# A change to a kernel

A Trainium2 kernel in Tile. Each change is traced through the code before it is run; then its result is given, and at the end why.

## The inputs

From the reference program:

~~~python
D_MODEL = 1024
BATCH = 1
SEQ = 256
DEPTH = 2
GRID_W = 64
CTX_LEN = 256
EPS = 1e-6
NEG_INF = -1e30
POOL_GROUPS = 4
POOL_GROUP_DIM = 128
POOL_DIM = POOL_GROUPS * POOL_GROUP_DIM
POOL_WINDOWS = (2, 4, 8, 16)
HEAD_DIM = 64
N_HEADS = 8
N_KV_HEADS = 2
GQA_GROUP = N_HEADS // N_KV_HEADS
Q_DIM = N_HEADS * HEAD_DIM
KV_DIM = N_KV_HEADS * HEAD_DIM
AB_IN_DIM = POOL_DIM + Q_DIM + 2 * KV_DIM
AB_OUT_DIM = POOL_DIM + Q_DIM
WINDOW = 128
BLOCK = 128
ROPE_THETA = 10000.0
GDN_HEADS = 8
GDN_HEAD_DIM = 128
GDN_DIM = GDN_HEADS * GDN_HEAD_DIM
CONV_K = 5
CHUNK = 64
GDN_IN_DIM = 4 * GDN_DIM + 4 * GDN_HEADS
D_FF = 2816
N_EXPERTS = 8
TOP_K = 2
D_EXPERT = 3584
kernel_name = 'hybrid_pool_swa_gdn_moe_dit'
_drawn_inputs = setup_inputs
def setup_inputs(seed: int = 0) -> dict:
    key = jax.random.key(seed)
    ks = jax.random.split(key, 40)
    f32 = jnp.float32
    D = D_MODEL
    def nrm(i, shape, scale):
        return jax.random.normal(ks[i], shape, f32) * scale
    def gain(i, n):
        return 1.0 + 0.05 * jax.random.normal(ks[i], (n,), f32)
    dt = jnp.exp(jax.random.uniform(ks[27], (2, GDN_HEADS), f32, minval=math.log(1e-3), maxval=math.log(1e-1)))
    dt_bias = dt + jnp.log(-jnp.expm1(-dt))
    return {
        'x': nrm(0, (BATCH, SEQ, D), 1.0),
        'c': nrm(1, (BATCH, D), 1.0),
        'ctx': nrm(2, (BATCH, CTX_LEN, D), 1.0),
        'c_ctx': nrm(3, (D,), 1.0),
        'l0_mod_w': nrm(4, (D, 6 * D), 0.5 * D ** -0.5),
        'l0_mod_b': nrm(5, (6 * D,), 0.02),
        'l0_mix_pre': gain(6, D),
        'l0_mix_post': gain(7, D),
        'l0_ffn_pre': gain(8, D),
        'l0_ffn_post': gain(9, D),
        'l0_w_in': nrm(10, (D, AB_IN_DIM), D ** -0.5),
        'l0_pool_w': nrm(11, (POOL_GROUPS, POOL_GROUP_DIM, POOL_GROUP_DIM), POOL_GROUP_DIM ** -0.5),
        'l0_pool_scale': gain(12, POOL_DIM),
        'l0_sinks': nrm(13, (N_HEADS,), 0.5),
        'l0_w_out': nrm(14, (AB_OUT_DIM, D), AB_OUT_DIM ** -0.5),
        'l0_ffn_w1': nrm(15, (D, D_FF), D ** -0.5),
        'l0_ffn_w3': nrm(16, (D, D_FF), D ** -0.5),
        'l0_ffn_w2': nrm(17, (D_FF, D), D_FF ** -0.5),
        'l1_mod_w': nrm(18, (D, 6 * D), 0.5 * D ** -0.5),
        'l1_mod_b': nrm(19, (6 * D,), 0.02),
        'l1_mix_pre': gain(20, D),
        'l1_mix_post': gain(21, D),
        'l1_ffn_pre': gain(22, D),
        'l1_ffn_post': gain(23, D),
        'l1_w_in': nrm(24, (D, GDN_IN_DIM), D ** -0.5),
        'l1_conv_w': nrm(25, (CONV_K, 3 * GDN_DIM), CONV_K ** -0.5),
        'l1_a_log': jnp.log(jax.random.uniform(ks[26], (2, GDN_HEADS), f32, minval=1.0, maxval=16.0)),
        'l1_dt_bias': dt_bias,
        'l1_out_norm': gain(28, GDN_HEAD_DIM),
        'l1_w_out': nrm(29, (GDN_DIM, D), GDN_DIM ** -0.5),
        'l1_router': nrm(30, (D, N_EXPERTS), D ** -0.5),
        'l1_moe_w1': nrm(31, (N_EXPERTS, D, D_EXPERT), D ** -0.5),
        'l1_moe_w3': nrm(32, (N_EXPERTS, D, D_EXPERT), D ** -0.5),
        'l1_moe_w2': nrm(33, (N_EXPERTS, D_EXPERT, D), D_EXPERT ** -0.5),
    }
def setup_inputs(seed=0):
    import zlib
    import numpy as np
    out = dict(_drawn_inputs(seed))
    spreads = {}
    factors = {'l0_sinks': 8.0, 'l1_mix_post': 2.87, 'l1_ffn_post': 4.36, 'l1_out_norm': 2.668}
    for name, (base, spread) in spreads.items():
        noise = np.random.default_rng([zlib.crc32(name.encode()), seed]).standard_normal(out[name].shape)
        drawn = base * np.exp(spread * noise) if base else spread * noise
        out[name] = jnp.asarray(drawn.astype(out[name].dtype))
    for name, factor in factors.items():
        out[name] = (out[name] * factor).astype(out[name].dtype)
    return out
~~~

## The kernel

This version passes the check below. Parts that the changes do not touch are left out, as marked.

~~~python
import math
from contextlib import ExitStack
import numpy as np
import concourse.bass as bass
import concourse.tile as tile
from concourse import mybir
from concourse._compat import with_exitstack
F32 = mybir.dt.float32
F32R = mybir.dt.float32r
I32 = mybir.dt.int32
BF16 = mybir.dt.bfloat16
AF = mybir.ActivationFunctionType
OP = mybir.AluOpType
AX = mybir.AxisListType
P = 128
D = 1024
KD = D // P
SEQ = 256
# ... lines 19 to 23 left out
FE = 3584
NCH = FE // 512
# ... lines 26 to 30 left out
NSM = 4
NLEAD = 3
NW = 28
NU = 10
NR = 6
# ... lines 36 to 47 left out
def _constants():
# ... lines 49 to 65 left out
    cols, at = [], 0
    for name, a in parts.items():
# ... lines 68 to 70 left out
        cols.append(a)
    return np.concatenate(cols, 1)
def _mixer_constants():
# ... lines 74 to 90 left out
    for g, w in enumerate((2, 4, 8, 16)):
        lo = np.clip(t - w // 2, 0, SEQ)
        hi = np.clip(t + w // 2, 0, SEQ)
        rc[g] = np.float32(1.0) / (hi - lo).astype(np.float32)
# ... lines 95 to 99 left out
def _layout(i):
# ... lines 101 to 127 left out
    for h0 in range(0, NH, 2):
        for c in (1, 2, 0, 3):
            for h in (h0, h0 + 1):
                at = c * NH * HD + h * HD
                blocks.append(w[:, at:at + HD].reshape(KD, P, HD).transpose(1, 0, 2))
                if c < 3:
                    taps.append(a["l1_conv_w"][:, at:at + HD].T)
# ... lines 135 to 141 left out
    for n in ("w1", "w3"):
        w_ = a["l1_moe_" + n].reshape(NE, 2, 4, P, NCH, 512).transpose(0, 4, 1, 3, 2, 5)
        o["moe" + n[1]] = w_.reshape(NE, NCH, 2, P, 2048)
    o["moe2"] = a["l1_moe_w2"].reshape(NE, NCH, 2, 2, P, D).transpose(0, 1, 2, 4, 3, 5).reshape(NE, NCH, 2, P, 2048)
    o["w_out1"] = a["l1_w_out"].reshape(4, 2, P, D).transpose(0, 2, 1, 3).reshape(4, P, 2048)
    return {k: np.ascontiguousarray(v) for k, v in o.items()}
class Ctx:
    pass
@with_exitstack
def trunk(ctx, tc, I, out, dbg=None, stop=None):
    nc = tc.nc
    dbg = dbg or {}
    V, S, G, TE = nc.vector, nc.scalar, nc.gpsimd, nc.tensor
    PSUM = bass.MemoryType.PSUM
    cp = ctx.enter_context(tc.tile_pool(name="cp", bufs=1))
    rawp = ctx.enter_context(tc.tile_pool(name="rawp", bufs=3))
    wp = ctx.enter_context(tc.tile_pool(name="wp", bufs=3))
# ... lines 159 to 165 left out
    def f(ap):
        return ap.bitcast(F32)
# ... lines 168 to 175 left out
        at, n = _CONST_COLS[name]
# ... lines 177 to 194 left out
        modc[l] = modc_
    colm = {}
    for l in ("l0", "l1"):
        colm_ = cp.tile([P, 6, KD, 2], F32, name=f"colm_{l}")
        colm[l] = colm_
    def load(src, pool=None):
        t = (pool or rawp).tile([P, 2048], F32, tag="raw", name="raw")
# ... lines 202 to 209 stand in the diff
    def mm3w(ps, ah, al, bh, bl, start, stop):
        TE.matmul(ps, ah, bh, start=start, stop=False)
        TE.matmul(ps, al, bh, start=False, stop=False)
        TE.matmul(ps, ah, bl, start=False, stop=stop)
    def mm3(ps, ah, al, bh, bl, start, stop):
        TE.matmul(ps, ah, bh, start=start, stop=False)
        TE.matmul(ps, ah, bl, start=False, stop=False)
        TE.matmul(ps, al, bh, start=False, stop=stop)
# ... lines 218 to 226 left out
        S.activation(r, ss, AF.Ln, bias=eps, scale=scale)
        S.activation(r, r, AF.Exp, scale=-0.5)
        return r
    def prenorm_row(x_, w2):
        ss = sp.tile([P, 2], F32, tag="ss2", name="ss2")
        xn = []
        for i in range(2):
            xn_ = w2()
            S.activation(xn_, x_[:, i * 512:(i + 1) * 512], AF.Square, accum_out=ss[:, i:i + 1])
            xn.append(xn_)
# ... lines 237 to 242 left out
    def to_hT(xns, r, ab, ps_of, name):
        A, B = ab
        both_ = hp.tile([P, KD, 2, SEQ], F32R, tag="hx", name=name + "x")
        hi, lo = both_[:, :, 0], both_[:, :, 1]
        hid[name, r] = hi, lo
        wide[name, r] = both_.rearrange("p k i t -> p k (i t)")
        for k2 in range(KD // 2):
            ps = ps_of()
            hf = w2()
            for j in range(2):
# ... lines 253 to 256 left out
                c = slice(j * SEQ, (j + 1) * SEQ)
                S.activation(hf[:, c], ps[:, c], AF.Identity, bias=B[:, k, r:r + 1], scale=A[:, k, r:r + 1])
            hs = hi[:, 2 * k2:2 * k2 + 2, :]
            hf = hf.rearrange("p (k t) -> p k t", k=2)
            S.activation(hs, hf, AF.Copy)
            V.tensor_sub(lo[:, 2 * k2:2 * k2 + 2, :], hf, f(hs))
# ... lines 263 to 265 left out
    def post_begin(ps, grow, ss, w2, junk_of=None):
        junk = (junk_of or w2)()
        S.activation(junk, ps, AF.Square, accum_out=ss)
# ... lines 269 to 271 left out
    def post_end(x_, tmps, ss):
# ... lines 273 to 275 left out
        for i, tmp in enumerate(tmps):
            xs = x_[:, i * 512:(i + 1) * 512]
            V.scalar_tensor_tensor(xs, tmp, r, xs, op0=OP.mult, op1=OP.add)
    def post_residual(x_, halves, grow, w2):
        ss = sp.tile([P, 2], F32, tag="ss2", name="ss2")
        tmps = [post_begin(ps, grow[i], ss[:, i:i + 1], w2) for i, ps in enumerate(halves)]
        post_end(x_, tmps, ss)
    xt = []
    for t in range(2):
        x_ = cp.tile([P, D], F32, name=f"x{t}")
        xt.append(x_)
    hp = ctx.enter_context(tc.tile_pool(name="hp", bufs=2))
# ... lines 288 to 292 left out
    S.activation(ce, cT, AF.Exp, scale=-1.0)
    V.tensor_scalar(ce, ce, 1.0, None, op0=OP.add)
# ... lines 295 to 297 left out
    for i in range(1):
        bt_ = cw.tile([P, 512], F32, name=f"bt{i}")
        G.memset(bt_, 0.0)
        bts.append(bt_)
    glast = cp.tile([P, D], F32, name="glast")
    def hT_tiles(n=T):
        hi, lo = [], []
        for i in range(2):
            both_ = hp.tile([P, 2, KD // 2, n], F32R, tag="hx", name="hh")
            hi.append(both_[:, 0])
            lo.append(both_[:, 1])
        return ([hi[k // 4][:, k % 4, :] for k in range(KD)], [lo[k // 4][:, k % 4, :] for k in range(KD)])
    WAIT = object()
    def flow(*lanes, lead=False):
        lanes = [[g_, rate, 0.0] for g_, rate in lanes]
        head = lanes[0]
        while lanes and not (lead and head not in lanes):
            moved = False
            for lane in list(lanes):
                lane[2] += lane[1]() if callable(lane[1]) else lane[1]
                while lane[2] >= 1:
                    r = next(lane[0], None)
# ... lines 320 to 331 left out
    gq = gqs.enter_context(tc.tile_pool(name="gq", bufs=2))
    l0 = ExitStack()
    xc = l0.enter_context(tc.tile_pool(name="xc", bufs=1))
    for t in range(2, 4):
        x_ = xc.tile([P, D], F32, name=f"x{t}")
        xt.append(x_)
    sinkb = xc.tile([P, 8], F32, name="sinkb")
    pools = xc.tile([P, 4], F32, name="pools")
    for t in range(4):
        src = I["x"] if t < 2 else I["ctx"]
        nc.sync.dma_start(xt[t], src[(t % 2) * P:(t % 2 + 1) * P, :])
# ... lines 343 to 351 left out
    def mod_load(l, j, load=load):
        return [load(I[l + "_mod"][j, s]) for s in range(2)]
    def mod_begin(l, j, load=load, raws=None):
        vec = j // 2
        raws = raws or mod_load(l, j, load)
        ps = psB()
        for k in range(KD):
            g = k % 4
            TE.matmul(ps[32 * g:32 * g + 32, :], cs[:, k, :], raws[k // 4][:, g * 512:(g + 1) * 512],
# ... lines 361 to 369 left out
    def mod_end(begun_):
        l, j, pt = begun_
        vec, half = j // 2, j % 2
        if vec in (2, 5):
            post = w2()
            src = I[l + "_post"][vec // 3:vec // 3 + 1, half * 512:(half + 1) * 512]
            nc.gpsimd.dma_start(post, src.to_broadcast([P, 512]))
            for r in range(2 if l == "l0" else 1):
                key = (l, vec, r)
                dst = glast[:, half * 512:(half + 1) * 512] if key == ("l1", 5, 0) else w2()
                rows.setdefault(key, []).append(dst)
# ... lines 381 to 383 left out
        else:
# ... lines 385 to 391 left out
            if vec in (1, 4):
# ... lines 393 to 395 left out
                ks = slice(half * 4, (half + 1) * 4)
                pre_b = pre[l][:, vec // 3, ks, None].to_broadcast([P, 4, 2])
                V.scalar_tensor_tensor(AB[l, vec // 3][0][:, ks], colm[l][:, vec, ks], 1.0, pre_b,
                                       op0=OP.add, op1=OP.mult)
    def mod_chunk(l, j, load=load, raws=None):
        mod_end(mod_begin(l, j, load, raws))
    begun = []
    def mod_next(l, j, load=load):
        begun.append(mod_begin(l, j, load))
        if len(begun) > 1:
            mod_end(begun.pop(0))
    def mod_rest():
        while begun:
            mod_end(begun.pop(0))
    rawx = l0.enter_context(tc.tile_pool(name="rawx", bufs=NX))
    turn0 = [0]
    def slab0(src):
        turn0[0] += 1
        return load(src, rawp if turn0[0] % (NX + 3) < 3 else rawx)
    hh, hl = hT_tiles()
    xnf = {}
    with ExitStack() as mx:
# ... lines 418 to 420 left out
        for k in range(KD):
            ps = psA()
            for t, xn in enumerate(xns):
# ... lines 424 to 426 left out
            xT.append(xT_)
# ... lines 428 to 462 left out
        def pool_mix(g, ps):
# ... lines 464 to 468 left out
            lo, hi, w = 0, 272, 1
            for s in range(g + 1):
                nx = mp.tile([P, 2, 272], F32, tag="us", name="us", bufs=2)
                if s == 0:
                    V.tensor_add(nx[:, :, 1:272], cur[:, :, 0:271], cur[:, :, 1:272])
                    lo = 1
                else:
                    h = w // 2
                    V.tensor_add(nx[:, :, lo + h:hi - h], cur[:, :, lo:hi - 2 * h], cur[:, :, lo + 2 * h:hi])
                    lo, hi = lo + h, hi - h
# ... lines 479 to 481 left out
            dT.append(dt_)
# ... lines 483 to 490 left out
        def block(ps, w, k0, k1):
            for k in range(k0, k1):
                c = slice(k * P, (k + 1) * P)
                mm3(ps, w[0][:, c], w[1][:, c], hh[k][:, :], hl[k][:, :], k == 0, k == KD - 1)
        def project():
            w = [split_w(raw_in[:, b * 1024:(b + 1) * 1024]) for b in range(2)]
# ... lines 497 to 500 left out
            kT.append(rope(ps[0]))
# ... lines 502 to 508 left out
            vrow.append(vr)
            yield True
            for s in (2, 3, 0, 1):
                raw = slab0(I["w_in"][s])
                if s == 3:
                    nc.sync.dma_start(poolw, I["pool_w"])
                for b in range(2):
                    w = split_w(raw[:, b * 1024:(b + 1) * 1024])
# ... lines 517 to 520 left out
                    else:
                        qT.append(rope(ps))
# ... lines 523 to 532 left out
                TE.matmul(ps, poolw[:, g, :], dT[g], start=True, stop=True)
                S.activation(ch[g][:, :], ps, AF.Copy, scale=pools[:, g:g + 1])
                V.scalar_tensor_tensor(cl[g][:, :], ps, pools[:, g:g + 1], f(ch[g][:, :]),
                                       op0=OP.mult, op1=OP.subtract)
                yield True
        def softmax(qt, kv):
            lat = qt < 2
            k0 = 0 if lat else SEQ
# ... lines 541 to 550 stand in the diff
            l4 = sp.tile([P, 4], F32, tag="l4", name="l4")
            mx_ = sp.tile([P, 4, 2], F32, tag="mx", name="mx")
            for g in range(4):
                h = 4 * kv + g
                n1 = nm[:, g:g + 1]
                ps = psA()
                TE.matmul(ps[:, :nk], qT[g][r64, qt * P:(qt + 1) * P], kT[0][r64, k0:], start=True, stop=True)
# ... lines 558 to 564 left out
                S.activation(prs[g][:, :nk], ps[:, :nk], AF.Exp, bias=n1, scale=0.125, accum_out=l4[:, g:g + 1])
# ... lines 566 to 571 left out
            for g in range(4):
                if g % 2:
                    S.activation(prs[g][:, :nk], prs[g][:, :nk], AF.Copy, scale=l4[:, g:g + 1])
                else:
                    V.tensor_scalar(prs[g][:, :nk], prs[g][:, :nk], l4[:, g:g + 1], None, op0=OP.mult)
            probs[qt, kv] = prs
            yield True
        probs = {}
        def read(qt):
# ... lines 581 to 584 left out
            for kt in range(nt):
                pT = []
                for kv in range(2):
# ... lines 588 to 595 left out
                    pT.append(pT_)
# ... lines 597 to 601 left out
            for g in range(4):
                c = slice(g * P, (g + 1) * P)
                q = slice(qt * P, (qt + 1) * P)
# ... lines 605 to 616 left out
        def soon(cond, gen):
            while not cond():
                yield WAIT
            yield from gen
        def chain(*gens):
            for g_ in gens:
                yield from g_
# ... lines 624 to 637 left out
        for n in range(2):
            for t in order:
                ys[t, n] = psA() if n == 0 else psB()
            for s in range(2):
                raw = slab0(I["w_out"][n, s])
                w = [split_w(raw[:, q * 1024:(q + 1) * 1024]) for q in range(2)]
                if n == 1 and s == 1:
                    early.append(mod_load("l0", 10, slab0))
                def product(t, q, kk):
                    k = 4 * s + 2 * q + kk
                    c = slice(kk * 512, (kk + 1) * 512)
                    tt = slice(t * P, (t + 1) * P)
                    mm3w(ys[t, n], ch[k][:, tt], cl[k][:, tt], w[q][0][:, c], w[q][1][:, c], k == 0, k == KD - 1)
                if s == 0:
                    for q in range(2):
                        for kk in range(2):
                            for t in order:
                                product(t, q, kk)
                else:
                    for t in order:
                        for q in range(2):
                            for kk in range(2):
                                product(t, q, kk)
# ... lines 661 to 670 left out
    by_pow.append(True)
    def ffn(half, acc_of, up_of, load, fill=lambda s: None):
        hi, hilo = hid["f", half][0], wide["f", half]
        acc = {}
        def up(s):
            g_ = w2()
            for b in range(2):
                raw = load(I["ffn13"][2 * s + b])
                hs = w2()
                for i in range(2):
                    ps2 = up_of()
                    wh, wl = split_w(raw[:, i * 1024:(i + 1) * 1024])
                    for k in range(KD):
                        c = slice(k * P, (k + 1) * P)
                        if k < KD - 1:
                            TE.matmul(ps2, wh[:, c], hilo[:, k], start=k == 0, stop=False)
                        TE.matmul(ps2[:, 0:SEQ], wl[:, c], hi[:, k], start=False, stop=False)
                        if k == KD - 1:
                            TE.matmul(ps2, wh[:, c], hilo[:, k], start=False, stop=True)
                    h_ = hs[:, i * SEQ:(i + 1) * SEQ]
                    S.activation(h_, ps2[:, SEQ:], AF.Copy)
                    V.tensor_add(h_, h_, ps2[:, 0:SEQ])
                ps = hs
                gs = g_[:, b * SEQ:(b + 1) * SEQ]
                sg = w2()[:, :SEQ]
                if half:
                    S.activation(sg, ps[:, :SEQ], AF.Silu)
                else:
                    S.activation(sg, ps[:, :SEQ], AF.Tanh, scale=0.5)
                    V.scalar_tensor_tensor(sg, sg, 1.0, ps[:, :SEQ], op0=OP.add, op1=OP.mult)
                V.tensor_mul(gs, sg, ps[:, SEQ:])
                yield True
            gh = gq.tile([P, 512], F32R, tag="gh", name="gh")
            gl = gq.tile([P, 512], F32R, tag="gl", name="gl")
            if half:
                S.activation(gh, g_, AF.Copy)
                V.tensor_sub(gl, g_, f(gh))
            else:
                S.activation(gh, g_, AF.Copy, scale=0.5)
                V.scalar_tensor_tensor(gl, g_, 0.5, f(gh), op0=OP.mult, op1=OP.subtract)
            parts.append((gh, gl))
        def down(s):
            raw = load(I["ffn2"][s])
            gh, gl = parts.pop(0)
            if not acc:
                for t in range(2):
                    for n in range(2):
                        acc[t, n] = acc_of()
            for q in range(2):
                fb = 2 * s + q
                wh, wl = split_w(raw[:, q * 1024:(q + 1) * 1024])
                for t in range(2):
                    for n in range(2):
                        tt = slice(q * SEQ + t * P, q * SEQ + (t + 1) * P)
                        c = slice(n * 512, (n + 1) * 512)
                        mm3w(acc[t, n], gh[:, tt], gl[:, tt], wh[:, c], wl[:, c], fb == 0, fb == FFB - 1)
            yield True
        parts = []
        for s in range(FFB // 2):
            yield from up(s)
            if s:
                yield from down(s - 1)
            fill(s)
        yield from down(FFB // 2 - 1)
        accs[half] = acc
    accs = {}
    def fill(s):
# ... lines 738 to 740 left out
        if s == 1:
            for _ in to_hT([xnf[0], xnf[1]], 0, AB["l0", 1], psB, "f"):
                pass
        if mods:
            mod_next(*mods.pop(0), slab0)
# ... lines 746 to 748 left out
    for _ in to_hT([xnf[2], xnf[3]], 1, AB["l0", 1], psB, "f"):
        pass
    begun.append(mod_begin("l0", 10, raws=early.pop()))
    post_end(xt[1], [tmps[1, 0], tmps[1, 1]], sss[1])
    def stream_hT(half, ps_of):
# ... lines 754 to 757 left out
        for t in range(2):
            xns.append(prenorm_row(xt[2 * half + t], w2))
            yield True
        yield from to_hT(xns, half, AB["l1", 0], ps_of, "j")
        ready_hT.append(half)
    ready_hT = []
    def until(cond):
        while not cond():
            yield WAIT
    def both(*gens):
        gens = list(gens)
        while gens:
            for g_ in list(gens):
                if next(g_, None) is None:
                    gens.remove(g_)
            yield True
    def after(*gens):
        for g_ in gens:
            yield from g_
    flow((ffn(1, psA, psB, slab0, fill), 1))
    down = ffn(0, psB, psA, load)
    flow((stream_hT(1, psA), 1), (down, R0), lead=True)
# ... lines 780 to 782 left out
    up = l1.enter_context(tc.tile_pool(name="up", bufs=NU, reuse_waits="tile", side="right"))
# ... lines 784 to 788 left out
    def u2():
        return up.tile([P, 512], F32, tag="u2", name="u2")
# ... lines 791 to 801 left out
    V.tensor_scalar(onorm, onorm, 0.5, None, op0=OP.mult)
# ... lines 803 to 805 left out
    raw = rawp.tile([P, 2048], F32, tag="raw", name="raw")
# ... lines 807 to 815 left out
    def col(i):
        return slice(i * P, (i + 1) * P)
    def decays(half):
        jh, jl = hid["j", half]
        ps = psA()
# ... lines 821 to 826 left out
        ps = psA()
# ... lines 828 to 840 left out
        S.activation(sgn, sgn, AF.Exp, scale=-1.0)
        S.activation(sgn, sgn, AF.Ln, bias=1.0)
# ... lines 843 to 849 left out
        ps = psA()
# ... lines 851 to 869 left out
    def blocks(p_, c, half, ps_of):
        jh, jl = hid["j", half]
        raw = load(I["w_qkvz"][p_, c])
        ps = ps_of()
        for h in range(2):
            wh, wl = split_w(raw[:, h * 1024:(h + 1) * 1024])
# ... lines 876 to 880 left out
        for ps in blocks(p_, c, half, ps_of):
# ... lines 882 to 894 left out
        S.activation(th, o, AF.Tanh, scale=0.5)
        V.scalar_tensor_tensor(o, th, 1.0, o, op0=OP.add, op1=OP.mult)
        ps = ps_of()
# ... lines 898 to 909 left out
        ps = ps_of()
# ... lines 911 to 915 left out
        active, at = [], 0
# ... lines 917 to 973 left out
        ps = psA()
# ... lines 975 to 980 left out
    def scores(u):
        g = decay[u.half]
        h0 = 2 * u.p
        u.P, u.QK = [], []
        for t in range(2):
# ... lines 986 to 994 left out
            def masked(dst, op):
                for d in range(2):
                    sg = 1 - 2 * d
# ... lines 998 to 1008 left out
            kk = psA()
# ... lines 1010 to 1013 left out
    def read_scores(u):
        for t in range(2):
            kk = psA()
# ... lines 1017 to 1021 left out
    def eliminate(us):
# ... lines 1023 to 1034 left out
        Y = w2()
# ... lines 1036 to 1054 left out
    def inverse(u, t):
        Pt = u.P[t].rearrange("p (s i) -> p s i", s=4)
        Ye = u2()
        for d in range(2):
            src = u.Y[t][d]
            src = (src[:, :, ::-1] if d == 0 else src)[:, :, None, :].to_broadcast([P, 2, 8, 16])
# ... lines 1061 to 1065 left out
        ps = psA()
# ... lines 1067 to 1071 left out
        ps = mm_heads(lambda i: Po[:, col(i)], lambda i: X[:, col(i)])
# ... lines 1073 to 1081 left out
        ps = psA()
        for i in range(4):
            TE.transpose(ps[:, col(i)], H[:, col(i)], ident)
        a, b = slice(0, 64), slice(64, 128)
# ... lines 1086 to 1090 left out
        ps = psA()
# ... lines 1092 to 1098 left out
        ps = psA()
# ... lines 1100 to 1107 left out
    def scan(u):
# ... lines 1109 to 1115 left out
        for step in range(2):
# ... lines 1117 to 1120 left out
            else:
                ps = mm_heads(lambda i: u.kT[:, ht(*tile_(i))], lambda i: st[:, col(i)])
                r = u2()
                for i in range(4):
                    h, t = tile_(i)
                    V.scalar_tensor_tensor(r[:, col(i)], ps[:, col(i)], g.neg_eg[:, i // 2, t, h0 + h:h0 + h + 1],
                                           u.vr[:, ht(h, t)], op0=OP.mult, op1=OP.add)
                rv = lambda i: r[:, col(i)]
                yield True
            ps = mm_heads(lambda i: Ti[tile_(i)[1]][:, col(i)], rv)
            last = lat and step == 1
            if not last:
                vs = u2()
                for d in range(2):
                    s = slice(256 * d, 256 * d + 256)
# ... lines 1136 to 1138 left out
            if lat:
                y = u2()
                S.activation(y, ps, AF.Copy)
                ps4 = mm_heads(lambda i: u.qT[:, ht(*tile_(i))], lambda i: st[:, col(i)])
                yield True
                ps5 = mm_heads(lambda i: u.QK[tt[i // 2]][:, col(i)], lambda i: y[:, col(i)])
                for d in range(2):
                    ot = u.o[:, 256 * tt[d]:256 * tt[d] + 256]
                    src = ps5[:, 256 * d:256 * d + 256]
                    if step == 0:
                        S.activation(ot, src, AF.Copy)
                    else:
                        V.tensor_add(ot, ot, src)
                    for h in range(2):
                        V.scalar_tensor_tensor(ot[:, col(h)], ps4[:, col(2 * d + h)], g.eg[:, d, tt[d], h0 + h:h0 + h + 1],
                                               ot[:, col(h)], op0=OP.mult, op1=OP.add)
            if not last:
                if step == 0:
                    ps = psA()
                    for i in range(4):
                        TE.transpose(ps[:, col(i)], u.kT[:, col(i)], ident)
                    kr = u2()
                    S.activation(kr, ps, AF.Copy)
                ps3 = mm_heads(lambda i: kr[:, ht(*tile_(i))], lambda i: vs[:, col(i)])
# ... lines 1163 to 1165 left out
                else:
                    for i in range(4):
                        h, t = tile_(i)
                        V.scalar_tensor_tensor(sn[:, col(i)], st[:, col(i)], g.cd[:, i // 2, t, h0 + h:h0 + h + 1],
                                               ps3[:, col(i)], op0=OP.mult, op1=OP.add)
# ... lines 1171 to 1174 left out
    def gated(u):
# ... lines 1176 to 1181 left out
        if not yhl:
            both_ = hp.tile([P, 2, KD, SEQ], F32R, tag="hx", name="yh")
            yhl.extend(both_[:, i] for i in range(2))
        yh, yl = yhl
        yield True
        on = u2()
        ps = psA()
        for t in range(2):
            for h in range(2):
                i = 2 * t + h
                S.activation(on[:, col(i)], u.o[:, col(i)], AF.Copy, scale=ss[:, i:i + 1])
                TE.transpose(ps[:, ht(h, t)], on[:, col(i)], ident)
        y = u2()
        V.scalar_tensor_tensor(y, ps, onorm, u.gate, op0=OP.mult, op1=OP.mult)
        hs = yh[:, 2 * u.p:2 * u.p + 2, :].rearrange("p k t -> p (k t)")
        S.activation(hs, y, AF.Copy)
        V.tensor_sub(yl[:, 2 * u.p:2 * u.p + 2, :].rearrange("p k t -> p (k t)"), y, f(hs))
# ... lines 1199 to 1229 left out
    def quad(i, half):
        us = []
        for p_ in (2 * i, 2 * i + 1):
# ... lines 1233 to 1237 left out
            us.append(u)
# ... lines 1239 to 1245 left out
    def pipe(gens):
        yield from staggered(gens, LAG)
        ended.append(True)
# ... lines 1249 to 1257 left out
    r1[0].home = dict(k=g2("gh"), P=g2("gl"), QK=x2)
    r1[1].home = dict(k=g2("gh"), P=x2, QK=x2 if NP > 5 else w2)
# ... lines 1260 to 1266 left out
        at = 2 * "kvqg".index(part[0])
# ... lines 1268 to 1270 left out
    def turned_logits(ps, src, first, last):
        tr = psA()
        for j in range(4):
            TE.transpose(tr[:, col(j)], src[:, col(j)], ident)
# ... lines 1275 to 1277 left out
        for j in range(4):
            TE.matmul(ps[:, 0:NE], T_[:, col(j)], rgain[:, (0 if first else 4) + j, :], start=first and j == 0,
                      stop=last and j == 3)
    def old_logits():
        V.tensor_mul(rgain, router, A1[:, :, 0:1].to_broadcast([P, KD, NE]))
        ps = psA()
# ... lines 1284 to 1287 left out
        for t in range(2):
            ps = psB()
            for n in range(2):
                for _ in turned_logits(ps, xt[t][:, n * 512:(n + 1) * 512], n == 0, n == 1):
                    pass
                yield True
            V.tensor_copy(lgold[:, t], ps[:, 0:NE])
    def output():
# ... lines 1296 to 1301 left out
        for s in range(4):
            yield from until(lambda: (r0 + r1)[s].step >= 5)
            raw = load(I["w_out1"][s])
            w = [split_w(raw[:, q * 1024:(q + 1) * 1024]) for q in range(2)]
            def product(t, n, q):
                k = 2 * s + q
                c = slice(n * 512, (n + 1) * 512)
                mm3w(acc[t, n], yhl[0][:, k, col(t)], yhl[1][:, k, col(t)], w[q][0][:, c], w[q][1][:, c],
# ... lines 1310 to 1322 left out
    flow((after(front(q0, lambda: True), back(q0), back(q1), back(r0), back(r1)), lambda: (RC, RC2)[0 in decay]),
# ... lines 1324 to 1326 left out
         (after(down, stream_hT(0, psB), decays(0)), RD),
# ... lines 1328 to 1332 left out
        return
    rw2 = ctx.enter_context(tc.tile_pool(name="rw2", bufs=NR, reuse_waits="tile", side="right"))
    turn = [0]
    spare = {}
    def slab(src):
        turn[0] += 1
        if turn[0] in spare:
# ... lines 1340 to 1351 stand in the diff
    raws0 = [slab(I[n][0, 0, 0]) for n in ("moe1", "moe3")]
    ready = [split_w(raws0[0][:, 0:1024])]
    grow = rows["l1", 2, 0]
    y = [Ctx(), Ctx()]
    def gained(t, n):
        S.activation(y[t].junk[n], acc[t, n], AF.Square, accum_out=y[t].ss[:, n:n + 1])
        V.tensor_mul(y[t].tmp[n], acc[t, n], grow[n])
# ... lines 1359 to 1364 left out
        V.scalar_tensor_tensor(xs, y[t].tmp[n], y[t].r2, xs, op0=OP.mult, op1=OP.add)
# ... lines 1366 to 1379 left out
    for n in range(2):
        next(a.turned[n])
    next(a.turned[0], None)
# ... lines 1383 to 1387 left out
    ready.append(split_w(raws0[1][:, 0:1024]))
    next(b.turned[0])
    next(a.turned[1], None)
    next(b.turned[1])
    squares(0)
    for n in range(2):
        next(b.turned[n], None)
# ... lines 1395 to 1399 left out
    mo = ctx.enter_context(tc.tile_pool(name="mo", bufs=1, reuse_waits="tile"))
    tm = ctx.enter_context(tc.tile_pool(name="tm", bufs=4, reuse_waits="tile"))
    def m2():
        return tm.tile([P, 512], F32, tag="m2", name="m2")
    lg = mo.tile([P, 2, NE], F32, name="lg")
    yacc = []
    xnh = mo.tile([P, 2, D], F32R, name="xnh")
    xnl = mo.tile([P, 2, D], F32R, name="xnl")
    def normed(t):
        for n in range(2):
            s = slice(n * 512, (n + 1) * 512)
            xn = m2()
# ... lines 1412 to 1414 left out
    def lows(t, n):
        s = slice(n * 512, (n + 1) * 512)
# ... lines 1417 to 1422 left out
    rank = mo.tile([P, 2, NE], F32, name="rank")
    picked = mo.tile([P, 2, NE], BF16, name="picked")
    def ranks(t):
        hf = mo.tile([P, SEQ], F32, tag="hf", name="hf", bufs=2)
        more, same = (hf[:, i * NE * NE:(i + 1) * NE * NE].rearrange("p (e j) -> p e j", e=NE) for i in range(2))
        other = lg[:, t, None, :].to_broadcast([P, NE, NE])
        mine = lg[:, t, :, None].to_broadcast([P, NE, NE])
        V.tensor_tensor(same, other, mine, op=OP.is_equal)
        V.tensor_tensor(more, other, mine, op=OP.is_gt)
# ... lines 1432 to 1445 left out
    ps = psB()
# ... lines 1447 to 1451 left out
    pos = mo.tile([P, 2, NE], F32, name="pos")
    V.scalar_tensor_tensor(pos, picked, -4096.0, ps[:, 0:2 * NE].rearrange("p (t e) -> p t e", t=2),
                           op0=OP.mult, op1=OP.add)
    most = mo.tile([P, 1], F32, name="most")
    dump("pos", pos)
    iota = C("iota")
    comb = mo.tile([P, 2, NE], F32, name="comb")
    most_i = mo.tile([P, 1], I32, name="most_i")
    totals = ps
    def gains():
        ohs = []
        for r in range(2):
            oh_ = mo.tile([P, 2, NE], F32, name=f"oh{r}")
            V.tensor_scalar(oh_, rank, float(r), None, op0=OP.is_equal)
            ohs.append(oh_)
        v0 = mo.tile([P, 2], F32, name="v0")
        V.tensor_reduce(v0, lg, axis=AX.X, op=OP.max)
        V.tensor_mul(lg, lg, ohs[1])
        e2 = mo.tile([P, 2], F32, name="e2")
        V.tensor_reduce(e2, lg, axis=AX.X, op=OP.add)
        V.tensor_sub(e2, e2, v0)
        S.activation(e2, e2, AF.Exp)
        g1 = mo.tile([P, 2], F32, name="g1")
        V.tensor_scalar(g1, e2, 1.0, None, op0=OP.add)
# ... lines 1476 to 1482 left out
    perm = mo.tile([P, nq, nq], F32, name="perm")
    over = mo.tile([P, NE], F32, name="over")
    index = mo.tile([P, nq], I32, name="index")
    pos_s = mo.tile([P, 2, nq], F32, name="pos_s")
    comb_s = mo.tile([P, 2, nq], F32, name="comb_s")
    fold = mo.tile([P, SMALL], F32, name="fold")
    def square(tile_):
        return tile_[:, :nq * nq].rearrange("p (a b) -> p a b", a=nq)
    def sort():
        key = mo.tile([P, SEQ], F32, tag="hf", name="hf", bufs=2)
        tmp = mo.tile([P, SEQ], F32, tag="hf", name="hf", bufs=2)
# ... lines 1494 to 1498 left out
        V.tensor_reduce(ranks_, square(tmp), axis=AX.X, op=OP.add)
# ... lines 1500 to 1504 left out
        for src, dst in ((pos, pos_s), (comb, comb_s)):
            for t in range(2):
                V.tensor_mul(square(tmp), perm, src[:, t, None, 1:NE].to_broadcast([P, nq, nq]))
# ... lines 1508 to 1514 left out
    def gathered(k, rhs, n, dst):
        ps = psA()
# ... lines 1517 to 1520 left out
        hf = mo.tile([P, SEQ], F32, tag="hf", name="hf", bufs=2)
        S.activation(hf[:, :n], ps[:, :n], AF.Identity, bias=B1[:, k, 0:1], scale=A1[:, k, 0:1])
        hi, lo = dst
        src = hf[:, :n] if n == P else hf[:, :n].rearrange("p (e s) -> p e s", e=NSM)
        S.activation(hi, src, AF.Copy)
        V.tensor_sub(lo, src, f(hi))
    def route_large(into, place):
        oh = mo.tile([P, 2, P], F32R, tag="oh", name="oh")
# ... lines 1529 to 1531 left out
        for k in range(KD):
            gathered(k, [oh[:, t, None, :].to_broadcast([P, 2, P]) for t in range(2)], P,
                     (into.x[:, k, 0, :], into.x[:, k, 1, :]))
            if k % 2:
                yield
        ps = psA()
        for t in range(2):
            TE.transpose(ps[:, col(t)], f(oh[:, t]), ident)
        oT = mo.tile([P, 2, P], F32R, tag="oT", name="oT", bufs=2)
        S.activation(oT.rearrange("p t s -> p (t s)"), ps[:, :SEQ], AF.Copy)
        into.oT = lambda t: oT[:, t]
    def route_small(x):
        oh = mo.tile([P, 2, NSM, 2, SMALL], F32R, name="ohs")
# ... lines 1545 to 1547 left out
                                pos_s[:, t, e:e + 1], op0=OP.add, op1=OP.is_equal)
        yield
        for k in range(KD):
            gathered(k, [oh[:, t, :, 0, :] for t in range(2)], SEQ, (x[:, k, :, 0:SMALL], x[:, k, :, SMALL:]))
            if k % 2:
                yield
        for h in range(2):
            ps = psA()
# ... lines 1556 to 1598 stand in the diff
                        at = (4 * i + b) * SMALL
                        TE.matmul(ps[:, at:at + SMALL], sg[i][:, col(b)], fold, start=True, stop=True)
                g = m2()
                S.activation(g[:, 0:256], ps[:, 0:256], AF.Silu)
                V.tensor_mul(g[:, 256:], g[:, 0:256], ps[:, 256:])
                g4 = g[:, 256:].rearrange("p (b s) -> p b s", b=4)
                gv = gh.rearrange("p (b i s) -> p b i s", b=4, i=2)
                S.activation(gv[:, :, 0, :], g4, AF.Copy)
                V.tensor_sub(gv[:, :, 1, :], g4, f(gv[:, :, 0, :]))
                return gh, None
            for b in range(4):
                TE.transpose(ps[:, col(b)], sg[:, col(b)], ident)
            gl = mo.tile([P, 512], F32R, tag="gl", name="gl")
            S.activation(gh, ps, AF.Copy)
            V.tensor_sub(gl, ps, f(gh))
            return gh, gl
        def down(c, ghl, between=None):
            gh, gl = ghl
            if not y:
                y.extend([psB(), psB()])
# ... lines 1619 to 1638 stand in the diff
            if not yacc:
                yacc_ = mo.tile([P, 2, D], F32, tag="hh", name="yacc")
                yacc.extend(yacc_[:, t] for t in range(2))
            for n in range(2):
                s = slice(n * 512, (n + 1) * 512)
                S.activation(yh_[:, s], y[n], AF.Copy)
                V.tensor_sub(yl_[:, s], y[n], f(yh_[:, s]))
            yield
            for t in range(2):
                for n in range(2):
                    s = slice(n * 512, (n + 1) * 512)
                    ps = psA()
                    TE.matmul(ps, into.oT(t), yh_[:, s], start=True, stop=False)
                    TE.matmul(ps, into.oT(t), yl_[:, s], start=False, stop=True)
                    if first:
                        V.tensor_scalar(yacc[t][:, s], ps, gain(t), None, op0=OP.mult)
                    else:
                        V.scalar_tensor_tensor(yacc[t][:, s], ps, gain(t), yacc[t][:, s], op0=OP.mult, op1=OP.add)
        into.up, into.turn, into.down, into.finish = up, turn_, down, finish
        return into
    xl_ = hp.tile([P, 2, KD, 2, P], F32R, tag="hx", name="xl")
    large = [Ctx() for _ in range(NE - NSM)]
    for i, into in enumerate(large):
        into.small, into.x = False, xl_[:, i % 2]
    ahead = route_large(large[0], lambda t: pos[:, t, 0:1])
    next(ahead)
# ... lines 1665 to 1669 left out
    oTs = mo.tile([P, NSM, 2, P], F32R, name="oTs")
    xs_ = hp.tile([P, KD, NSM, P], F32R, tag="hx", name="xs")
    def sorted_experts():
        for at in range(nq):
            number = nc.values_load(index[0:1, at:at + 1], engines=[mybir.EngineType.SP], min_val=1, max_val=NE - 1)
            def w(n, c, s, number=number):
                return I[n][bass.ds(number, 1), c, s].rearrange("o p f -> (o p) f")
            if at < NSM:
                into = Ctx()
                into.small = True
                into.x = lambda k, at=at: xs_[:, k, at, :]
                into.oT = lambda t, at=at: oTs[:, at, t]
                small.append(into)
            else:
                into = large[at - NSM + 1]
            expert(w, into, lambda t, at=at: comb_s[:, t, at:at + 1])
    def units():
        for c in range(NLEAD):
            yield large[0], c
        ls = [(i, c) for i in range(NE - NSM) for c in range(NCH)][NLEAD:]
        for i in range(NSM):
            for c in range(NCH):
                yield small[i], c
                if ls:
                    j, c_ = ls.pop(0)
                    yield large[j], c_
# ... lines 1696 to 1704 stand in the diff
            sort()
            aheads = [route_small(xs_)]
# ... lines 1707 to 1722 stand in the diff
            i = large.index(into) + 1
            aheads.append(route_large(large[i], lambda t, i=i: pos_s[:, t, NSM + i - 1:NSM + i]))
        for _ in range(3 if n < 3 else 1):
            if n and aheads:
# ... lines 1727 to 1734 stand in the diff
    with tc.If(n_most > CAP):
        with tc.For_i(0, NE) as e:
            one = mo.tile([P, 2, 2], F32, name="one")
            for t in range(2):
                V.scalar_tensor_tensor(one[:, t, 0:1], pos[:, t, bass.ds(e, 1)], -float(CAP), over[:, bass.ds(e, 1)],
                                       op0=OP.add, op1=OP.add)
            V.tensor_copy(one[:, :, 1:2], comb[:, :, bass.ds(e, 1)])
            into = Ctx()
            into.small = False
            x_ = hp.tile([P, 2, KD, 2, P], F32R, tag="hx", name="xl")
            into.x = x_[:, 0]
            for _ in route_large(into, lambda t: one[:, t, 0:1]):
                pass
# ... lines 1748 to 1754 stand in the diff
    halves = [(t, n, slice(n * 512, (n + 1) * 512)) for t in range(2) for n in range(2)]
    tmps = [post_begin(yacc[t][:, s], rows["l1", 5, 0][n], sss[t][:, n:n + 1], m2, psA) for t, n, s in halves]
    rs = [rstd_of_two(ss) for ss in sss]
    for (t, n, s), tmp in zip(halves, tmps):
        V.scalar_tensor_tensor(xt[t][:, s], tmp, rs[t], xt[t][:, s], op0=OP.mult, op1=OP.add)
        nc.sync.dma_start(out[0, t * P:(t + 1) * P, s], xt[t][:, s])
def kernel(**inputs):
# ... lines 1762 to 1774 left out
~~~

## The check

Each version is built for the chip and then run in the instruction-level simulator with its race detector on. The run must end, and the outputs must be finite and agree with the reference within bounds. A version can fail by a data race, a semaphore race, a deadlock, NaN or inf, wrong values, a read of memory that it has not written, or a refusal by the build. The simulator fills memory that was never written with NaN and refuses most reads of bytes that still belong to an earlier tile. Tile gives a tile its slot at its first write; tiles of one tag take their slots in the order in which the code first writes them, while other ready work may be reordered; a deadlock over slots is found when the kernel is built. The race detector takes semaphore waits and drains, with what follows from them, as order. Queue order serves between TensorE's matmuls and transposes, except in the row-tile case below; on another engine it does not order a compute instruction's write after an earlier compute instruction's read, whatever the distance. It also counts as data races, when nothing orders them, two engines on one PSUM bank and 32-partition quadrant, reads included; two matmuls from different row tiles of one tiling mode into one bank and quadrant; and two Pool instructions in which different Q7 cores both read or both write the same 16 partitions, the cores being counted from each operand's start partition. A wait on an engine's compute instruction covers its earlier compute instructions. Most reads of SBUF or PSUM bytes last written under another tensor's name are refused, padding included.

## Change 1, to the kernel above

~~~diff
--- before.py
+++ after.py
@@ -202,8 +202,8 @@
         nc.sync.dma_start(t, src)
         return t
     def split_w(src, n=1024):
-        hi = wp.tile([P, n], F32R, tag="whi", name="whi")
-        lo = wp.tile([P, n], F32R, tag="wlo", name="wlo")
+        both_ = wp.tile([P, 2, n], F32R, tag="w", name="w")
+        hi, lo = both_[:, 0], both_[:, 1]
         S.activation(hi, src, AF.Copy)
         V.tensor_sub(lo, src, f(hi))
         return hi, lo
@@ -541,10 +541,8 @@
             nk = T - k0
             r64 = slice(64 * kv, 64 * kv + 64)
             if kv == 0:
-                prs = []
-                for tag in ("whi", "wlo"):
-                    pr = wp.tile([P, 1024], F32, tag=tag, name="pr")
-                    prs += [pr[:, 0:512], pr[:, 512:1024]]
+                pr = wp.tile([P, 4, 512], F32, tag="w", name="pr")
+                prs = [pr[:, g] for g in range(4)]
             else:
                 prs = [w2() for g in range(4)]
             nm = sp.tile([P, 4], F32, tag="nm", name="nm")
@@ -1340,12 +1338,17 @@
             t = spare[turn[0]]()
             nc.sync.dma_start(t, src)
             return t
-        n = turn[0] - 1 - sum(j < turn[0] for j in spare)
-        return load(src, rawp if n % (NR + 3) < 3 else rw2)
+        return load(src, rw2)
+    def split_slab(src):
+        hi = rawp.tile([P, 2048], F32R, tag="raw", name="whi")
+        lo = wp.tile([P, 2048], F32R, tag="w", name="wlo")
+        S.activation(hi, src, AF.Copy)
+        V.tensor_sub(lo, src, f(hi))
+        return hi, lo
     raw2 = hp.tile([P, 2, 2048], F32, tag="hx", name="raw")
     for j, tag in enumerate(("hh", "hl")):
         spare[1 + j] = lambda j=j: raw2[:, j]
-        spare[NR + 6 + j] = lambda tag=tag: mo.tile([P, 2048], F32, tag=tag, name="raw")
+        spare[NR + 3 + j] = lambda tag=tag: mo.tile([P, 2048], F32, tag=tag, name="raw")
     region = ExitStack()
     region.enter_context(tc.manual_schedule(engines={mybir.EngineType.DVE, mybir.EngineType.Activation,
                                                      mybir.EngineType.PE}))
@@ -1556,43 +1559,61 @@
             for i in range(4):
                 TE.transpose(ps[:, col(i)], f(oh[:, i % 2, 2 * h + i // 2].rearrange("p a s -> p (a s)")), ident)
             S.activation(oTs[:, 2 * h:2 * h + 2].rearrange("p e t s -> p (e t s)"), ps, AF.Copy)
+    pending = []
+    def later(*work):
+        for g_ in pending[:]:
+            g_()
+        pending[:] = work
     def expert(w, into, gain, first=False):
         y = []
         small_ = into.small
         def up(c, ahead=None, raws=None, between=None):
             h1, h3 = psA(), psA()
+            def high(ps, wh, k, s):
+                if small_:
+                    TE.matmul(ps, into.x(k), wh[:, s], start=k == 0, stop=False)
+                else:
+                    TE.matmul(ps, into.x[:, k, 0, :], wh[:, s], start=k == 0, stop=False)
+                    TE.matmul(ps, into.x[:, k, 1, :], wh[:, s], start=False, stop=False)
+            def low(ps, wl, k, s):
+                TE.matmul(ps, into.x(k) if small_ else into.x[:, k, 0, :], wl[:, s], start=False, stop=k == KD - 1)
             for kh in range(2):
                 if kh and between:
                     between()
-                raw1, raw3 = raws or [slab(w(n, c, kh)) for n in ("moe1", "moe3")]
-                raws = None
-                for q in range(2):
-                    if ahead:
+                if raws and not kh:
+                    for q in range(2):
                         next(ahead, None)
-                    for raw_, ps in ((raw1, h1), (raw3, h3)):
-                        wh, wl = ready.pop(0) if ready else split_w(raw_[:, q * 1024:(q + 1) * 1024])
-                        ks = [(4 * kh + 2 * q + kk, slice(kk * 512, (kk + 1) * 512)) for kk in range(2)]
-                        if small_:
-                            for k, s in ks:
-                                TE.matmul(ps, into.x(k), wh[:, s], start=k == 0, stop=False)
-                            for k, s in ks:
-                                TE.matmul(ps, into.x(k), wl[:, s], start=False, stop=k == KD - 1)
-                        else:
-                            for k, s in ks:
-                                mm3w(ps, into.x[:, k, 0, :], into.x[:, k, 1, :], wh[:, s], wl[:, s], k == 0,
-                                     k == KD - 1)
-            if small_:
-                hs = [m2(), m2()]
-                S.activation(hs[0], h1, AF.Copy)
-                S.activation(hs[1], h3, AF.Copy)
-                return hs
-            sg = m2()
-            S.activation(sg, h1, AF.Silu)
-            V.tensor_mul(sg, sg, h3)
-            return sg
-        def turn_(sg):
+                        for raw_, ps in zip(raws, (h1, h3)):
+                            wh, wl = ready.pop(0) if ready else split_w(raw_[:, q * 1024:(q + 1) * 1024])
+                            for kk in range(2):
+                                s = slice(kk * 512, (kk + 1) * 512)
+                                high(ps, wh, 2 * q + kk, s)
+                                low(ps, wl, 2 * q + kk, s)
+                    next(ahead, None)
+                    next(ahead, None)
+                    continue
+                for name, ps in (("moe1", h1), ("moe3", h3)):
+                    wh, wl = split_slab(slab(w(name, c, kh)))
+                    ks = [(4 * kh + i, slice(i * 512, (i + 1) * 512)) for i in range(4)]
+                    for k, s in ks:
+                        high(ps, wh, k, s)
+                    def lows_(ps=ps, wl=wl, ks=ks):
+                        for k, s in ks:
+                            low(ps, wl, k, s)
+                    later(lows_)
+            def hidden():
+                if small_:
+                    into.sg = [m2(), m2()]
+                    S.activation(into.sg[0], h1, AF.Copy)
+                    S.activation(into.sg[1], h3, AF.Copy)
+                else:
+                    into.sg = m2()
+                    S.activation(into.sg, h1, AF.Silu)
+                    V.tensor_mul(into.sg, into.sg, h3)
+            pending.append(hidden)
+        def turn_(sg, final=False):
             ps = psA()
-            gh = mo.tile([P, 512], F32R, tag="gh", name="gh")
+            gh = (tm if final else mo).tile([P, 512], F32R, tag="m2" if final else "gh", name="gh")
             if small_:
                 for i in range(2):
                     for b in range(4):
@@ -1619,20 +1640,17 @@
             for fh_ in range(2):
                 if fh_ and between:
                     between()
-                raw_ = slab(w("moe2", c, fh_))
-                for q in range(2):
-                    b = 2 * fh_ + q
-                    wh, wl = split_w(raw_[:, q * 1024:(q + 1) * 1024])
-                    start, stop = c == 0 and b == 0, c == NCH - 1 and b == 3
-                    halves = [slice(n * 512, (n + 1) * 512) for n in range(2)]
-                    if small_:
-                        for n, s in enumerate(halves):
-                            TE.matmul(y[n], gh[:, col(b)], wh[:, s], start=start, stop=False)
-                        for n, s in enumerate(halves):
-                            TE.matmul(y[n], gh[:, col(b)], wl[:, s], start=False, stop=stop)
-                    else:
-                        for n, s in enumerate(halves):
-                            mm3w(y[n], gh[:, col(b)], gl[:, col(b)], wh[:, s], wl[:, s], start, stop)
+                wh, wl = split_slab(slab(w("moe2", c, fh_)))
+                parts_ = [(2 * fh_ + q, n, slice(q * 1024 + n * 512, q * 1024 + (n + 1) * 512))
+                          for q in range(2) for n in range(2)]
+                for b, n, s in parts_:
+                    TE.matmul(y[n], gh[:, col(b)], wh[:, s], start=c == 0 and b == 0, stop=False)
+                    if not small_:
+                        TE.matmul(y[n], gl[:, col(b)], wh[:, s], start=False, stop=False)
+                def lows_(wl=wl, parts_=parts_):
+                    for b, n, s in parts_:
+                        TE.matmul(y[n], gh[:, col(b)], wl[:, s], start=False, stop=c == NCH - 1 and b == 3)
+                later(lows_)
         def finish():
             yhl_ = mo.tile([P, 2, D], F32R, tag="hl", name="yhl_")
             yh_, yl_ = yhl_[:, 0], yhl_[:, 1]
@@ -1696,9 +1714,13 @@
     last = None
     ending, aheads = [], []
     count = NE * NCH
+    def begin_end(into):
+        ending.append(into.finish())
+        next(ending[0])
     for n, (into, c) in enumerate(units()):
         if n == 0:
-            sg = into.up(c, ahead, raws0)
+            into.up(c, ahead, raws0)
+            later()
             for _ in ahead:
                 pass
             gains()
@@ -1707,16 +1729,15 @@
             next(aheads[0])
         else:
             got = []
-            sg = into.up(c, between=lambda: got.append(last.turn(last.sg)))
+            into.up(c, between=lambda: got.append(last.turn(last.sg)))
+            if n == count - 1:
+                last.down(last.c, got.pop(), lambda: got.append(into.turn(into.sg, True)))
+            else:
+                last.down(last.c, got[0])
             if ending:
                 next(ending.pop(), None)
-            if n == count - 1:
-                last.down(last.c, got.pop(), lambda: got.append(into.turn(sg)))
-            else:
-                last.down(last.c, got[0])
             if last.c == NCH - 1:
-                ending.append(last.finish())
-                next(ending[0])
+                pending.append(lambda last=last: begin_end(last))
         if n == 1:
             sorted_experts()
         if into in large and c == 0 and into is not large[-1]:
@@ -1727,8 +1748,12 @@
                 if next(aheads[0], 0) == 0:
                     aheads.pop(0)
         last = into
-        last.sg, last.c = sg, c
+        last.c = c
     last.down(last.c, got[0])
+    later()
+    while ending:
+        for _ in ending.pop():
+            pass
     for _ in last.finish():
         pass
     n_most = nc.values_load(most_i[0:1, 0:1], min_val=0, max_val=SEQ + CAP - SMALL)
@@ -1748,7 +1773,10 @@
             expert(lambda n, c, s: I[n][bass.ds(e, 1), c, s].rearrange("o p f -> (o p) f"), into,
                    lambda t: one[:, t, 1:2])
             for c in range(NCH):
-                into.down(c, into.turn(into.up(c)))
+                into.up(c)
+                later()
+                into.down(c, into.turn(into.sg))
+                later()
             for _ in into.finish():
                 pass
     sss = [sp.tile([P, 2], F32, tag="ss2", name="ss2") for t in range(2)]
~~~

### Trace

1. The hunks in order.
- `split_w`: tags `whi`/`wlo` (two 4 KiB tiles) become one 8 KiB tile of tag `w` in `wp`, bufs 3.
- `softmax`: two 4 KiB tiles become one `[P, 4, 512]` tile of tag `w`.
- `slab`: always `rw2`. New `split_slab` puts hi in `rawp` tag `raw` and lo in `wp` tag `w`. Spare indices move from NR+6 to NR+3.
- `later`/`pending`, `up`: the low-half matmuls and the evacuation of `h1`, `h3` (`hidden`) are deferred.
- `turn_`: with `final`, `gh` comes from `tm` tag `m2`.
- `down`: low-half matmuls are deferred.
- Unit loop: `begin_end` goes through `pending`, the `ending` step moves after `down`, and flushes are added at the end.
- `tc.If` body: explicit `later()` calls.

2. Space. `wp` had 3*(4096+4096) = 24576 bytes and now has 3*8192 = 24576. `split_slab`'s lo is 2048*4 = 8192 bytes, equal to the slot. Its hi is 8192 bytes, equal to a `raw` slot. `gh` in `tm` is 512*4 = 2048 bytes, an `m2` slot. No growth is printed. A use of `whi` in an omitted line would add a tag, but the printed lines show none.

3. `softmax`. `prs = [pr[:, g] for g in range(4)]` gives four `[P, 512]` views. The old halves were the same size, and one slot of each tag was held before where one `w` slot is held now. Does coupling hi and lo starve the pool? A slot now frees when both halves are read. In `block` and in `ffn` both halves feed the same matmul group, so the later release comes with that group. At `w_out`, two pairs are live out of 3. The holding count is unchanged.

4. Slab counter. Turns 1 and 2 are `raws0` in `raw2`. Unit 0, kh=1 uses turns 3 and 4; `up(1)` uses 5 to 8, so exactly six `rw2` tiles are first used. `down(0)` takes turns 9 and 10, which are `spare[NR + 3 + j]` with NR = 6, in `mo` tags `hh` and `hl`. `mo` exists by then, since the lambdas run only at that turn. `yacc` (tag `hh`) and `yhl_` (tag `hl`) come first in `large[0].finish`, many units later, after both slabs were split.

5. Unit 0. One `next(ahead)` ran before the loop, giving only the one-hots `oh`. In `up`, q=0 runs `next` (k=0,1) and q=1 runs `next` (k=2,3), and those q trips read k=0..1 and k=2..3. Two more `next` calls finish k=4,5 and k=6,7; the `oT` part runs in `for _ in ahead` after `up`. kh=1 reads k=4..7, all written. `ready` holds the two q=0 pairs, popped in the order h1, h3, as they were appended. q=1 splits `raws0` columns 1024 to 2047. `continue` skips only the kh=0 slab path. At kh=1, `raws and not kh` is false, so `split_slab` runs.

6. Deferral in a middle `up(n)`. moe1 kh0: highs, then `later` runs the previous down's last lows and possibly `begin_end`; pending = [lows1]. moe3 kh0: highs, lows1 run; pending = [lows3]. kh=1: `between`, moe1 highs, lows3; moe3 highs, lows1'; pending = [lows3'], then `hidden` is appended. Does any start flag clear a partial sum? `start=k == 0` stands only on the first high matmul of each bank; the lows have `start=False`. PSUM writes of matmuls land in issue order by the Trainium skill's PSUM page. `stop` is on the k=7 low, which is last. `ps`, `wl` and `ks` are bound as defaults, so no closure picks up a later trip's value.

7. Who writes `into.sg` before it is read? `up(0)` is followed by `later()`, so `hidden` ran. In iteration 1, `between` calls `last.turn(last.sg)` at kh=1, where `last` is the same `into` but `hidden(1)` has not run, so this is unit 0's sg. `down(0)`'s first `later` then runs lows3' and `hidden(1)`. Every later iteration repeats this. In the last (n=55), `down(5, ...)` flushes `hidden(55)` at fh_=0, and `between` at fh_=1 reads the new `into.sg`.

8. Deferred reads of `gh` and `gl`. Both `mo` tags have one slot. The fh_=1 lows of `down(n-1)` run in the first `later` of `up(n+1)`, at moe1 kh0. The next `turn_` writes `gh` at kh=1 of that `up`, so every reader is written before the new tile. At n=55 the turn falls inside a down that still reads the old `gh`, and `final` puts the new one in `tm`. Is `gl` then overwritten? Large units left after the three leads are 28-3 = 25 and small units are 28, so the last three units are all small and return `gh, None`. No `gl` is touched.

9. `m2` slots, bufs 4. For the last unit: two sg tiles, then `g`, then `gh`, four in all. Unit 54's sg and g were read in its turn during `up(55)`, so they free without anything behind the new tiles. The final down reads `gh` and `finish` takes no `m2`. No cycle.

10. lo and hi slots. A lo is read one slab later, so the previous and the current lo are live, two of 3. Writing lo number s+1 comes after lows s-1 in code order, and those need only their own slab. At most one further lo is prefetched. hi is read at once, with 3 slots. `rw2` tiles free after the ACT and DVE reads.

11. PSUM. Could `h1`, `h3` held longer exhaust `psA`? Between the end of `up(n)` and the first `later` in `down(n-1)` nothing takes `psA`. In an `up` after unit 0's, the only extra is turn's `ps`, the same three as before. The second stage of `finish` takes `psA` after `down`, when `hidden` has run; that is why the `ending` line moved. The routing in `aheads` also follows a flush. For `y`: at c=6 pending is [lows, begin_end], so the y banks are read after the final stop. This happens in the next `up`, before the down that would first write a new expert's `y`. Two experts' `y` stay interleaved as before, in separate tiles.

12. `ending`. `begin_end` asks for `ending[0]` on an empty list: an entry pushed in `up(n+1)` is popped after `down` in that same iteration, before another can be pushed. `last=last` is bound. `large[0]` finishes first, so the `first` write of `yacc` precedes its accumulations. The last unit's finish follows `later()`, and `while ending` is normally empty.

13. `tc.If` body. `pending` is empty at entry after `later()`. In the loop, `up`, `later`, `down`, `later` leave nothing across trips, and `finish` sees complete `y`. `begin_end` is never appended there.

14. Operands. hi and lo are F32R written by ACT and DVE, both allowed on SBUF, and all tensors start at partition 0. Matmul widths stay at 512 columns, one bank. Only the accumulation order changes, so the result moves by rounding.

15. Weighing: the riskiest new access is the deferred low matmul reading a one-slot `gh` after `down` returned. It closes by the first `later(lows_)` of the next `up` and by `tag="m2" if final`. Remaining risk lies in omitted users of the old tags and in the scheduler's treatment of the changed pools. The forecast is a pass.

Verdict before the run: it passes the check (chance of passing: 83 in 100).

### Result

The version passed the check. It also gave the right result on a Trainium2 chip.

## Why change 1 passed

A near version deadlocked:

~~~text
DeadlockException: Deadlock detected!
Tile gh_17142 (needed by I-17154, InstActivation from kernel.py::1627) is waiting for a slot of tag 'gh' (without tag= or offset=, a tile's tag is its name) of pool 'mo' (bufs=1); all of that tag's slots are held by gh_17081.
If the tiles on a line above must be live at the same time, raise bufs= for their tag or give some of them another tag.
  line 1799, in kernel: with tile.TileContext(nc) as tc:
~~~

From that version to this one:

~~~diff
--- before.py
+++ after.py
@@ -1612,7 +1612,7 @@
                     V.tensor_mul(into.sg, into.sg, h3)
             pending.append(hidden)
-        def turn_(sg):
+        def turn_(sg, final=False):
             ps = psA()
-            gh = mo.tile([P, 512], F32R, tag="gh", name="gh")
+            gh = (tm if final else mo).tile([P, 512], F32R, tag="m2" if final else "gh", name="gh")
             if small_:
                 for i in range(2):
@@ -1731,10 +1731,10 @@
             got = []
             into.up(c, between=lambda: got.append(last.turn(last.sg)))
+            if n == count - 1:
+                last.down(last.c, got.pop(), lambda: got.append(into.turn(into.sg, True)))
+            else:
+                last.down(last.c, got[0])
             if ending:
                 next(ending.pop(), None)
-            if n == count - 1:
-                last.down(last.c, got.pop(), lambda: got.append(into.turn(into.sg)))
-            else:
-                last.down(last.c, got[0])
             if last.c == NCH - 1:
                 pending.append(lambda last=last: begin_end(last))
~~~

The easiest place to break is the last unit. There `last.down(last.c, got.pop(), lambda: ...)` calls `turn_` between its two halves. The deferred low products of the first half, and all products of the second, still read the old `gh`. Tag `gh` in `mo` has one slot. The passing version writes the new tile through `(tm if final else mo).tile(...)` with tag `m2`, so it need not wait for those reads. In every other unit `turn_` runs inside `up`, after the first `later(lows_)` has issued the old tile's last reads.

The near version calls `into.turn(into.sg)` there. Its build reports `gh_17142` waiting, with the slot held by `gh_17081`, at an activation; likely this is the copy into the new `gh`. The second half's low products read the old tile and are deferred into the final `down`, where the code writes them after high products that read the new tile into the same `y`. The rule is the message's: a tile waits for a slot until its holder is released.

The kernel before the change also turned inside that `down` with one `gh` slot and passed. The diff's removed lines show what protected it: there too the second half's split is written after the copy, but all products that read the old `gh`, the low ones included, were issued inside that `down`, before any product that reads the new one.

The near version also ran the `ending` step before `down`, hence the second stage of `finish` before `hidden` had freed `h1` and `h3`. The message does not name that.

The trace in hindsight. The forecast was right. Step 8 decided it: at the last unit the old `gh` is still read, and `final` places the new tile in `tm`. Step 9 closed the follow-up, counting two `sg` tiles, `g` and `gh` in the four `m2` slots. Step 11 explained the moved `ending` line. Step 10's claim about at most one further prefetched lo, and the bank budget behind step 11, rested on scheduling and pool lines left out. The pass settles the doubt in step 15 about omitted users of the old tags and the scheduler, and the run on a Trainium2 chip gave the right result too.

To carry over. When reads of a tile from a one-slot tag are deferred past the call that made them, find each place where the next tile of that tag is written, and read by products into the same `y`, before those reads are issued, the special-cased last trip included, and check that it has another slot, or issue those reads first.
